# A change to a kernel

A Trainium2 kernel in Tile. Each change is traced through the code before it is run; then its result is given, and at the end why.

## The inputs

From the reference program:

~~~python
D_MODEL = 2048
BATCH = 1
SEQ = 256
DEPTH = 1
GDN_HEADS = 8
GDN_HEAD_DIM = 128
GDN_WIDTH = GDN_HEADS * GDN_HEAD_DIM
GDN_CONV = 4
GDN_CHUNK = 64
MOBA_HEADS = 8
MOBA_HEAD_DIM = 128
MOBA_WIDTH = MOBA_HEADS * MOBA_HEAD_DIM
MOBA_BLOCK = 256
MOBA_TOPK = 3
MOBA_QBLOCK = 64
ROPE_THETA = 500000.0
ROPE_DIM = MOBA_HEAD_DIM // 4
D_FF = 5632
FFN_CONV = 3
NORM_EPS = 1e-6
NEG_INF = -1e30
IN_SPLITS = (3 * GDN_WIDTH, GDN_HEADS, GDN_HEADS, GDN_WIDTH, 3 * MOBA_WIDTH, D_MODEL, D_MODEL)
IN_DIM = sum(IN_SPLITS)
MIX_WIDTH = D_MODEL
POOL_WIDTH = MIX_WIDTH // 2
RWKV_WIDTH = MIX_WIDTH - POOL_WIDTH
POOL_WINDOWS = (2, 4, 8, 16)
N_POOL_GROUPS = len(POOL_WINDOWS)
POOL_GROUP = POOL_WIDTH // N_POOL_GROUPS
HEAD_SIZE = 64
N_RWKV_HEADS = RWKV_WIDTH // HEAD_SIZE
D_DECAY_LORA = 64
D_AAA_LORA = 64
D_MV_LORA = 32
D_GATE_LORA = 160
D_FF_2 = 4 * D_MODEL
D_PLE = 256
GN_EPS = 64e-5
SHIFT_WIDTH = 3 * RWKV_WIDTH + D_DECAY_LORA + D_AAA_LORA + D_GATE_LORA
def setup_inputs(seed=0):
    out = dict(first_inputs(seed))
    for name, value in second_inputs(seed + 1).items():
        if name != "x":
            out[name + "_2"] = value
    return out
def setup_inputs(seed=0):
    import zlib
    import numpy as np
    out = dict(_drawn_inputs(seed))
    spreads = {}
    factors = {'ln1': 3.78,
     'gdn_norm': 6.972,
     'ln2': 3.351,
     'ffn_conv_bias': 6.657,
     'attn_norm_2': 3.914,
     'k_k_2': 59.2,
     'k_a_2': 3.153,
     'gn_g_2': 60.472,
     'gn_b_2': 63.992,
     'mlp_norm_2': 12.21,
     'ple_norm_2': 200.0,
     'final_norm_2': 21.348,
     'pool_scale_2': 3.318,
     'p_2': 8.0,
     'w_ple_gate_2': 8.0,
     'w_ple_proj_2': 8.0}
    for name, (base, spread) in spreads.items():
        noise = np.random.default_rng([zlib.crc32(name.encode()), seed]).standard_normal(out[name].shape)
        drawn = base * np.exp(spread * noise) if base else spread * noise
        out[name] = jnp.asarray(drawn.astype(out[name].dtype))
    for name, factor in factors.items():
        out[name] = (out[name] * factor).astype(out[name].dtype)
    return out
~~~

## The kernel

This version passes the check below. Parts that the changes do not touch are left out, as marked.

~~~python
import math
from contextlib import ExitStack
import numpy as np
import concourse.bass as bass
import concourse.tile as tile
from concourse import mybir
from concourse._compat import with_exitstack
F32 = mybir.dt.float32
F32R = mybir.dt.float32r
I32 = mybir.dt.int32
AF = mybir.ActivationFunctionType
ALU = mybir.AluOpType
AX = mybir.AxisListType
T = 256
D = 2048
KT = 16
KC = 2
NEG = -1e30
WINDOWS = (2, 4, 8, 16)
def _const_tables():
    p = np.arange(128)[:, None]
    f = np.arange(128)[None, :]
    t0, t1, t2 = [], [], []
    def add(tables, name, a):
        for t in tables:
            t.append((name, np.broadcast_to(a, (128, a.shape[1])).astype(np.float32)))
# ... lines 27 to 37 left out
    add([t1], "freq", np.tile(inv, 8)[:, None])
    add([t1], "sgn", np.tile(np.repeat([-1.0, 1.0], 16), 4)[:, None])
# ... lines 40 to 51 left out
        out.append((np.ascontiguousarray(np.concatenate([a for _, a in tab], axis=1)), cols))
    return out
CONSTS = _const_tables()
_t0 = float(np.float32(np.round(2 * math.pi * 2 ** 6) / 2 ** 6))
_t1 = float(np.round((2 * math.pi - _t0) * 2 ** 20) / 2 ** 20)
TWO_PI = (_t0, _t1, float(np.float32(2 * math.pi - _t0 - _t1)))
PI_LO = 3.1415925
PARAMS = [
# ... lines 60 to 64 left out
PROW, NROW = {}, []
for _i, _ps in enumerate(PARAMS):
    _o = 0
    for _n, _r in _ps:
        PROW[_n] = (_i, _o)
        _o += _r
    NROW.append(_o)
NPT = [-(-r // 128) for r in NROW]
def lockstep(gens):
    gens = list(gens)
    while gens:
        gens = [g for g in gens if next(g, gens) is not gens]
def flat(ap):
    names = " ".join(f"a{i}" for i in range(len(ap.shape)))
    return ap.rearrange(f"{names} -> ({names})")
@with_exitstack
def two_blocks_kernel(ctx: ExitStack, tc: tile.TileContext, I: dict, out: bass.AP, dbg=None):
    nc = tc.nc
    dbg = dbg or {}
    cpool = ctx.enter_context(tc.tile_pool(name="cpool", bufs=1))
    wraw = ctx.enter_context(tc.tile_pool(name="wraw", bufs=3))
    whi = ctx.enter_context(tc.tile_pool(name="whi", bufs=3))
    wlo = ctx.enter_context(tc.tile_pool(name="wlo", bufs=3))
    tmp = ctx.enter_context(tc.tile_pool(name="tmp", bufs=2))
    dram = ctx.enter_context(tc.tile_pool(name="dram", bufs=1, space=bass.MemoryType.DRAM))
    phase = ExitStack()
    quad = phase.enter_context(tc.tile_pool(name="quad", bufs=1))
    pp = ctx.enter_context(tc.tile_pool(name="pp", bufs=2, space=bass.MemoryType.PSUM))
    ps = ctx.enter_context(tc.tile_pool(name="ps", bufs=4, space=bass.MemoryType.PSUM))
    act, mm = nc.scalar.activation, nc.tensor.matmul
    tt, stt, ts = nc.vector.tensor_tensor, nc.vector.scalar_tensor_tensor, nc.vector.tensor_scalar
    tabs = {}
    def load_consts(i, pool, queue):
        a, cols = CONSTS[i]
        t = pool.tile([128, a.shape[1]], F32, tag=f"C{i}", name=f"C{i}", bufs=1)
        queue.dma_start(t, I[f"consts{i}"])
        for name, (o, w) in cols.items():
            tabs[name] = t[:, o:o + w]
    PT = [(quad, cpool)[i].tile([128, NPT[i] * 128], F32, tag=f"PT{i}", name=f"PT{i}") for i in range(2)]
    x = cpool.tile([128, KT, T], F32, tag="x", name="x")
    def c(name, lo=0, hi=128):
        return tabs[name][lo:hi]
    load_consts(0, cpool, nc.sync)
    ident, one = c("ident"), c("one")
    def prm(name, i, lo=0, hi=128, n=1):
        t, o = PROW[name]
        return PT[t][lo:hi, o + i:o + i + n]
    cnt = [0]
    def nm(s):
        cnt[0] += 1
        return f"{s}_{cnt[0]}"
    def Q(i, dt=F32, shape=(128, 4, T), name="q"):
        return quad.tile(list(shape), dt, tag=f"Q{i}", name=nm(name))
    def tm(tag, F, dt=F32, bufs=2, p=128, pool=None):
        shape = [p] + (list(F) if isinstance(F, (tuple, list)) else [F])
        return (pool or tmp).tile(shape, dt, tag=tag, name=nm(tag), bufs=bufs)
    def wk(tag, F, dt=F32, bufs=2, p=128):
        return tm(tag, F, dt, bufs, p, quad)
    def psum(F=512, p=128):
        shape = [p] + (list(F) if isinstance(F, (tuple, list)) else [F])
        return ps.tile(shape, F32, tag="ps", name=nm("ps"))
    def dump(name, ap):
        if name in dbg:
            nc.sync.dma_start(dbg[name], ap)
    xtok = [[Q(4 * i + q, shape=(128, 512), name="xtok") for q in range(4)] for i in range(2)]
    stq = [Q(8 + i, shape=(128, NPT[i], 128), name="stage") for i in range(2)]
    def load_param(name, rows, queue):
        t, o = PROW[name]
        src = flat(I[name])
        full = src.shape[0] // 128
        r = 0
        while r < full:
            g = o + r
            n = min(full - r, 128 - g % 128)
            queue.dma_start(stq[t][g % 128:g % 128 + n, g // 128],
                            src[r * 128:(r + n) * 128].rearrange("(a b) -> a b", b=128))
            r += n
        rem = src.shape[0] - full * 128
        if rem:
            g = o + full
            queue.dma_start(stq[t][g % 128:g % 128 + 1, g // 128, :rem], src[full * 128:].rearrange("(a b) -> a b", a=1))
    def place_params(t, i, n):
        pt = psum()
        nc.tensor.transpose(pt[:, :n], stq[t][:n, i], ident[:n, :n])
        act(PT[t][:, i * 128:i * 128 + n], pt[:, :n], AF.Copy)
    def other_params():
        t, o = PROW["mu_shift_2"]
        nc.gpsimd.memset(stq[1][:, (o + 26) // 128], 0.0)
        for ps_ in PARAMS:
            for name, rows in ps_:
                if name != "gdn_conv":
                    load_param(name, rows, nc.sync)
        for t in range(2):
            for i in range(NPT[t]):
                place_params(t, i, min(128, NROW[t] - 128 * i))
    ln_rows = tm("nacc", (2, T), bufs=1)[:16, 0, :128]
    nc.scalar.dma_start(ln_rows, I["ln1"].rearrange("o (a b) -> (o a) b", b=128))
    for q in range(4):
        for i in range(2):
            nc.sync.dma_start(xtok[i][q], I["x"][0, i * 128:(i + 1) * 128, q * 512:(q + 1) * 512])
    load_consts(1, quad, nc.scalar)
    load_param("gdn_conv", 96, nc.scalar)
    def rsqrt(dst, src, t):
        ts(out=t.bitcast(I32), in0=src.bitcast(I32), scalar1=1, scalar2=None, op0=ALU.logical_shift_right)
        ts(out=dst.bitcast(I32), in0=t.bitcast(I32), scalar1=-1, scalar2=0x5F3759DF, op0=ALU.mult, op1=ALU.add)
        for f in (3.0, 12.0, 768.0):
            tt(out=t, in0=dst, in1=dst, op=ALU.mult)
            tt(out=t, in0=t, in1=src, op=ALU.mult)
            stt(dst, t, -f, dst, ALU.add, ALU.mult)
        ts(out=dst, in0=dst, scalar1=-1.0 / 8192, scalar2=None, op0=ALU.mult)
    def tiny(shape):
        return tm("tiny", shape, bufs=8)
    def spread(col):
        p2 = psum()
        for i in range(2):
            mm(p2[:, i * 128:(i + 1) * 128], col[:, i:i + 1].to_broadcast([128, 128]), ident, start=(i == 0), stop=True,
               skip_group_check=True)
        rb = tm("rstd", T)
        act(rb, p2[:, :T], AF.Copy)
        return rb
    class Norm:
        def __init__(self, w, w2=None):
            self.w, self.w2 = w, w2
            self.h = cpool.tile([128, KT, T], F32R, tag="xh", name=nm("xh"))
            self.l = cpool.tile([128, KT, T], F32R, tag="xl", name=nm("xl"))
            self.acc = tm("nacc", (2, T), bufs=1)
        def square(self, j, k, add, **kw):
            if k == 0:
                act(self.acc[:, j], x[:, k], AF.Square, **kw)
            else:
                sq = tm("nsq", T, bufs=2)
                act(sq, x[:, k], AF.Square, **kw)
                add(out=self.acc[:, j], in0=self.acc[:, j], in1=sq, op=ALU.add)
        def split(self, k):
            s, w = x[:, k], self.w(k)
            act(self.h[:, k], s, AF.Identity, scale=w)
            stt(self.l[:, k], s, w, self.h[:, k].bitcast(F32), ALU.mult, ALU.subtract)
        def squares(self, k):
            self.square(0, k, nc.gpsimd.tensor_tensor)
            if self.w2 is not None:
                self.square(1, k, tt, scale=self.w2(k))
        def tile(self, k):
            self.split(k)
            self.squares(k)
        def mean(self, j):
            p = psum()
            for i in range(2):
                mm(p[:, i:i + 1], self.acc[:, j, i * 128:(i + 1) * 128], one, start=(i == 0), stop=True,
                   skip_group_check=True)
            m = tiny(2)
            ts(out=m, in0=p[:, :2], scalar1=1.0 / D, scalar2=None, op0=ALU.mult)
            return m
        def finish(self):
            m, r = self.mean(0), tiny(2)
            ts(out=m, in0=m, scalar1=1e-6, scalar2=None, op0=ALU.add)
            rsqrt(r, m, tiny(2))
            return r
        def ops(self):
            return [(self.h[:, k], self.l[:, k]) for k in range(KT)]
    def load_w(W, k0, nk, c0, ncol):
        r = wraw.tile([128, nk, ncol], F32, tag="raw", name=nm("raw"))
        nc.sync.dma_start(r, W[k0 * 128:(k0 + nk) * 128, c0:c0 + ncol].rearrange("(t p) c -> p t c", p=128))
        h = whi.tile([128, nk, ncol], F32R, tag="hi", name=nm("hi"))
        act(h, r, AF.Copy)
        l = wlo.tile([128, nk, ncol], F32R, tag="lo", name=nm("lo"))
        tt(out=l, in0=r, in1=h.bitcast(F32), op=ALU.subtract)
        return h, l
    def group(W, k0, ops, c0, widths, evac):
        nk = len(ops)
        P = pp.tile([128, 4, T], F32, tag="pp", name=nm("pp"))
        ncol = sum(widths)
        kn = max(KC, min(16, 1024 // ncol // 2 * 2))
        for kc in range(0, nk, kn):
            n = min(kn, nk - kc)
            h, l = load_w(W, k0 + kc, n, c0, ncol)
            for j in range(n):
                k = kc + j
                xh, xl = ops[k]
                o = 0
                for m, w in enumerate(widths):
                    first = k == 0 and (m % 2 == 0 or widths[m - 1] < w)
                    last = k == nk - 1
                    mm(P[:w, m], h[:, j, o:o + w], xh, start=first, stop=False, skip_group_check=True)
                    mm(P[:w, m], h[:, j, o:o + w], xl, start=False, stop=False, skip_group_check=True)
                    mm(P[:w, m], l[:, j, o:o + w], xh, start=False, stop=last, skip_group_check=True)
                    o += w
        for m, w in enumerate(widths):
            evac(m, P[:w, m])
    F4 = (128,) * 4
    def split(hi, lo, src):
        act(hi, src, AF.Copy)
        tt(out=lo, in0=src, in1=hi.bitcast(F32), op=ALU.subtract)
    pt = psum()
    nc.tensor.transpose(pt[:, :16], ln_rows, ident[:16, :16])
    ln1 = tm("fa", KT, bufs=1)
    nc.vector.tensor_copy(ln1, pt[:, :16])
    n1 = Norm(lambda k: ln1[:, k:k + 1])
    for k in range(KT):
        if k % 2 == 0:
            p = psum((2, T))
        for i in range(2):
            nc.tensor.transpose(p[:, k % 2, i * 128:(i + 1) * 128], xtok[i][k // 4][:, k % 4 * 128:k % 4 * 128 + 128], ident)
        if k % 2 == 1:
            nc.vector.tensor_copy(x[:, k - 1:k + 1], p)
            n1.split(k - 1)
            n1.split(k)
    for k in range(KT):
        n1.squares(k)
    r1 = spread(n1.finish())
    place_params(0, 0, 96)
    w_in = I["w_in"][0]
    xs = n1.ops()
    def conv_silu(dst, p, f):
        pad = tm("pad", T + 16)
        nc.gpsimd.memset(pad[:, :3], 0.0)
        tt(out=pad[:, 3:T + 3], in0=p, in1=r1, op=ALU.mult)
        a = tm("cva", T, bufs=3)
        act(a, pad[:, 3:T + 3], AF.Identity, scale=prm("gdn_conv", 72 + f))
        for j in range(3):
            stt(a, pad[:, j:j + T], prm("gdn_conv", 24 * j + f), a, ALU.mult, ALU.add)
        act(dst, a.rearrange("p (a b) -> p a b", a=2), AF.Silu)
    LO, HI = slice(0, 64), slice(64, 128)
    kq, vv = {}, {}
    def gdn_proj(half):
        kq[half] = [Q(3 * half + j, shape=(128, 2, 2, 2, 128), name="gdkq") for j in range(2)]
        vv[half] = Q(3 * half + 2, name="gdv")
        for j, part in enumerate("qkv"):
            f0 = 8 * j + 4 * half
            def ev(m, p):
                if part == "v":
                    dst = vv[half][:, m].rearrange("p (a b) -> p a b", a=2)
                else:
                    dst = kq[half][m // 2][:, m % 2, :, 1 - j]
                conv_silu(dst, p, f0 + m)
            group(w_in, 0, xs, f0 * 128, F4, ev)
    zs = {}
    def z_proj(half):
        dst = Q(6 + half, name="zs")
        zs[half] = dst
        def ev(m, p):
            t = tm("cva", T, bufs=3)
            tt(out=t, in0=p, in1=r1, op=ALU.mult)
            act(dst[:, m], t, AF.Silu)
        group(w_in, 0, xs, 3088 + half * 512, F4, ev)
    oah = [Q(8 + i, F32R, name="oah") for i in range(2)]
    oal = [Q(10 + i, F32R, name="oal") for i in range(2)]
    G = wk("G", (8, 2, 8), bufs=1)
    beta, gc, eg, kds, nbe, g, t0, t1 = (G[:, i] for i in range(8))
    def gdn_gates():
        ab = tm("cva", T, bufs=3)[:16]
        group(w_in, 0, xs, 3072, (16,), lambda m, p: tt(out=ab, in0=p, in1=r1[:16], op=ALU.mult))
        hp = tm("hp", (2, 8), bufs=1)
        nc.gpsimd.dma_start(hp[:, 0], I["gdn_a_log"][0:1, :].to_broadcast([128, 8]))
        nc.gpsimd.dma_start(hp[:, 1], I["gdn_dt_bias"][0:1, :].to_broadcast([128, 8]))
        abt = tm("abt", (2, 16), bufs=1)
        p = psum()
        for i in range(2):
            nc.tensor.transpose(p[:, i * 16:(i + 1) * 16], ab[:, i * 128:(i + 1) * 128], ident[:16, :16])
        nc.vector.tensor_copy(abt, p[:, :32].rearrange("p (a b) -> p a b", a=2))
        act(t0, abt[:, :, 0:8], AF.Exp, scale=-1.0)
        ts(out=t0, in0=t0, scalar1=1.0, scalar2=None, op0=ALU.add)
        nc.vector.reciprocal(beta, t0)
        y = tm("y8", (2, 8), bufs=1)
        tt(out=y, in0=abt[:, :, 8:16], in1=hp[:, 1:2].to_broadcast([128, 2, 8]), op=ALU.add)
        ts(out=t0, in0=y, scalar1=0.0, scalar2=None, op0=ALU.max)
        stt(t1, t0, -2.0, y, ALU.mult, ALU.add)
        act(t1, t1, AF.Exp)
        sa = tm("sa8", (2, 8), bufs=1)
        s2 = tm("s28", (2, 8), bufs=1)
        ts(out=s2, in0=t1, scalar1=2.0, scalar2=None, op0=ALU.add)
        nc.vector.reciprocal(s2, s2)
        tt(out=sa, in0=t1, in1=s2, op=ALU.mult)
        tt(out=s2, in0=sa, in1=sa, op=ALU.mult)
        ts(out=t1, in0=s2, scalar1=2.0 / 17, scalar2=2.0 / 15, op0=ALU.mult, op1=ALU.add)
        for d in (13, 11, 9, 7, 5, 3, 1):
            tt(out=t1, in0=t1, in1=s2, op=ALU.mult)
            ts(out=t1, in0=t1, scalar1=2.0 / d, scalar2=None, op0=ALU.add)
        tt(out=t1, in0=t1, in1=sa, op=ALU.mult)
        tt(out=t0, in0=t0, in1=t1, op=ALU.add)
        ea = tm("ea8", 8, bufs=1)
        act(ea, hp[:, 0], AF.Exp)
        for i in range(2):
            stt(g[:, i], t0[:, i], -1.0, ea, ALU.mult, ALU.mult)
        p = psum()
        mm(p[:, 0:16], c("upper"), g, start=True, stop=True)
        mm(p[:, 16:32], c("ones"), g, start=False, stop=True, skip_group_check=True)
        nc.vector.tensor_copy(gc, p[:, 0:16].rearrange("p (a b) -> p a b", a=2))
        act(eg, gc, AF.Exp)
        tt(out=kds, in0=p[:, 16:32].rearrange("p (a b) -> p a b", a=2), in1=gc, op=ALU.subtract)
        act(kds, kds, AF.Exp)
        stt(nbe, beta, -1.0, eg, ALU.mult, ALU.mult)
    def gdn_scales(half):
        p = psum()
        for m in range(4):
            sq = wk("E", (2, 2, 128), bufs=1)
            act(sq, kq[half][m // 2][:, m % 2], AF.Square)
            for i in range(2):
# ... lines 362 to 366 left out
        ts(out=n, in0=p[:, :16].rearrange("p (a b c) -> p a b c", a=2, b=2), scalar1=1e-6, scalar2=None, op0=ALU.add)
        F = tm("gsc", (6, 2, 4))
        rsqrt(F[:, 0:2], n, tiny((2, 2, 4)))
        rk, rq, bk, kdr, nber, egq = (F[:, i] for i in range(6))
        ts(out=rq, in0=rq, scalar1=128 ** -0.5, scalar2=None, op0=ALU.mult)
        tt(out=bk, in0=beta[:, :, hs], in1=rk, op=ALU.mult)
        tt(out=kdr, in0=kds[:, :, hs], in1=rk, op=ALU.mult)
        tt(out=nber, in0=nbe[:, :, hs], in1=rk, op=ALU.mult)
        tt(out=egq, in0=eg[:, :, hs], in1=rq, op=ALU.mult)
# ... lines 376 to 392 left out
        tt(out=mg, in0=ga.unsqueeze(2).to_broadcast([128, 2, 2, 128]), in1=pb, op=ALU.mult)
# ... lines 394 to 399 left out
        pt = psum((4, 128))
# ... lines 401 to 409 left out
    def gdn_post(h, scales, pre):
        half, m = divmod(h, 4)
        rk, rq, bk, kdr, nber, egq = scales
        KQ = kq[half][m // 2][:, m % 2]
# ... lines 414 to 424 left out
        ot = wk("e", (2, 128))
# ... lines 426 to 439 left out
        tt(out=ot[:, 1], in0=pv[:, 1], in1=qs, op=ALU.add)
# ... lines 441 to 445 left out
        ts(out=so, in0=so, scalar1=1.0 / 128, scalar2=1e-6, op0=ALU.mult, op1=ALU.add)
# ... lines 447 to 451 left out
        pt = psum()
# ... lines 453 to 459 left out
    def gdn_half(half):
        sc = gdn_scales(half)
        pre = [gdn_pre(4 * half + m, sc) for m in range(4)]
        Z = inverse16([p[0][:, 0] for p in pre], 2)
        lockstep(gdn_inverse(pre[m:m + 2], Z[:, m:m + 2]) for m in (0, 2))
        for m in (0, 2):
            lockstep(gdn_post(4 * half + m + i, sc, pre[m + i]) for i in range(2))
    def inverse16(At, n):
# ... lines 468 to 470 left out
        s1 = dram.tile([nh * n, 8 * step], F32, tag="s1", name=nm("s1"), bufs=2)
        s2 = dram.tile([2, npart, 256], F32, tag="s2", name=nm("s2"), bufs=2)
        U, Y = (wk(t, T)[:npart].rearrange("p (a b) -> p a b", a=16) for t in ("Ei", "Ei"))
# ... lines 474 to 478 left out
        for t in range(1, 16):
            w = wk("ivp", (16, 16))[:npart, :t, :t]
            tt(out=w, in0=Y[:, :t, :t], in1=U[:, :t, t:t + 1].rearrange("p a b -> p b a").to_broadcast([npart, t, t]),
               op=ALU.mult)
            nc.vector.tensor_reduce(Y[:, :t, t], w, axis=AX.X, op=ALU.add, negate=True)
        nc.sync.dma_start(s2[1], Y.rearrange("p a b -> p (a b)"))
        nc.gpsimd.tensor_copy(U, Y.rearrange("p a b -> p b a"))
        nc.sync.dma_start(s2[0], U.rearrange("p a b -> p (a b)"))
        Z = wk("Z", (nh, n, 2, 16), bufs=1)
        for j in range(2):
            s = s2[j]
            nc.sync.dma_start(Z[:, :, :, j].rearrange("p a b c -> p (a b) c"), bass.AP(tensor=s.tensor, offset=s.offset,
                                                     ap=[[16, 128], [2048, nh * n], [1, 16]]))
        return Z
    def inverse64(At, Z, tag, first=()):
        n = len(At)
        X = wk(tag, (n, 2, 64))
        nc.gpsimd.tensor_tensor(out=X.rearrange("p n j (b t) -> p (n j) b t", t=16),
                                in0=Z.rearrange("p n j t -> p (n j) t").unsqueeze(2).to_broadcast([128, 2 * n, 4, 16]),
                                in1=c("bm16").rearrange("p (b t) -> p b t", t=16).unsqueeze(1)
                                .to_broadcast([128, 2 * n, 4, 16]), op=ALU.mult)
        yield
        for w in (16, 32):
# ... lines 502 to 505 left out
            P = wk("ivp", (n, 64))
            tt(out=P, in0=pq, in1=c(f"lv{w}").unsqueeze(1).to_broadcast([128, n, 64]), op=ALU.mult)
            yield
            pd = psum((n, 2, 64))
            for i in range(n):
                for s in (LO, HI):
                    mm(pd[s, i, 1], P[s, i], X[s, i, 1], start=(i == 0), stop=True, skip_group_check=True)
                    if w == 16 or s in first:
                        mm(pd[s, i, 0], X[s, i, 1], P[s, i], start=False, stop=True, skip_group_check=True)
            if w == 32:
                return X, pd
            tt(out=X, in0=X, in1=pd, op=ALU.subtract)
            yield
    def gdn_inverse(pre, Z):
        At = [p[0][:, 0, i] for p in pre for i in range(2)]
        X, pd = yield from inverse64(At, Z.rearrange("p h n j t -> p (h n) j t"), "X", (LO,))
        tt(out=X[LO, :, 0], in0=X[LO, :, 0], in1=pd[LO, :, 0], op=ALU.subtract)
        for s in (LO, HI):
            for h in range(2):
                o = slice(2 * h, 2 * h + 2)
                tt(out=pre[h][0][s, 0, :, s], in0=X[s, o, 1], in1=pd[s, o, 1], op=ALU.subtract)
        yield
        pq = psum((4, 64))
        for i in range(4):
            mm(pq[HI, i], At[i][LO, HI], X[LO, i, 0], start=(i == 0), stop=True, skip_group_check=True)
        P = wk("ivp", (4, 64))
        act(P[HI], pq[HI], AF.Copy)
        yield
        pd = psum((4, 64))
        for i in range(4):
            mm(pd[LO, i], P[HI, i], At[i][HI, HI], start=(i == 0), stop=True, skip_group_check=True)
        for h in range(2):
            act(pre[h][0][LO, 0, :, HI], pd[LO, 2 * h:2 * h + 2], AF.Copy, scale=-1.0)
        yield
    rope = tm("nacc", (2, T), bufs=1)[:32]
    posi = tm("nsq", T, dt=I32, bufs=2)[:32]
    nc.gpsimd.dma_start(posi, I["positions"][0:1, :].to_broadcast([32, T]))
    ang = tm("cva", T, bufs=3)[:32]
    nc.vector.tensor_copy(ang, posi)
    ts(out=ang, in0=ang, scalar1=c("freq", 0, 32), scalar2=None, op0=ALU.mult)
    for j, shift in ((0, 0.25), (1, 0.0)):
        n = tm("cva", T, bufs=3)[:32]
        ts(out=n, in0=ang, scalar1=1.0 / (2 * math.pi), scalar2=shift, op0=ALU.mult, op1=ALU.add)
        ts(out=n, in0=n, scalar1=12582912.0, scalar2=None, op0=ALU.add)
        ts(out=n, in0=n, scalar1=12582912.0, scalar2=None, op0=ALU.subtract)
        r = rope[:, j]
        stt(r, n, -TWO_PI[0], ang, ALU.mult, ALU.add)
        for part in TWO_PI[1:]:
            stt(r, n, -part, r, ALU.mult, ALU.add)
        if j == 0:
            ts(out=r, in0=r, scalar1=math.pi / 2, scalar2=None, op0=ALU.add)
        ts(out=r, in0=r, scalar1=PI_LO, scalar2=-PI_LO, op0=ALU.min, op1=ALU.max)
        act(r, r, AF.Sin)
    ts(out=rope[:, 1], in0=rope[:, 1], scalar1=c("sgn", 0, 32), scalar2=None, op0=ALU.mult)
    def rotate(d):
        sh = tm("cva", T, bufs=3)[:32]
        nc.vector.stream_shuffle(sh, d, [(i + 16) % 32 for i in range(32)])
        nc.gpsimd.tensor_tensor(out=d, in0=d, in1=rope[:, 0], op=ALU.mult)
        nc.gpsimd.tensor_tensor(out=sh, in0=sh, in1=rope[:, 1], op=ALU.mult)
        nc.gpsimd.tensor_tensor(out=d, in0=d, in1=sh, op=ALU.add)
    qb = {}
    def attn_proj(half):
        qb[half] = [Q((12, 0)[half] + j, name="qb") for j in range(3)]
        for j in range(3):
            dst = qb[half][j]
            def ev(m, p):
                tt(out=dst[:, m], in0=p, in1=r1, op=ALU.mult)
                if j < 2:
                    rotate(dst[:32, m])
            group(w_in, 0, xs, 4112 + 1024 * j + 512 * half, F4, ev)
    obh, obl = {}, {}
    def attn_head(h):
# ... lines 578 to 585 left out
        s = wk("A", (4, 128))
        tt(out=s[:, 0:4:2], in0=p[:, 0:4:2], in1=c("amask").unsqueeze(1).to_broadcast([128, 2, 128]), op=ALU.add)
        act(s[:, 1], p[:, 1], AF.Copy)
        mx, sm = tiny(2), tiny(2)
        rng = ((0, 0, 1), (1, 1, 3))
        for i, a, b in rng:
            nc.vector.tensor_reduce(mx[:, i:i + 1], s[:, a:b], axis=AX.XY, op=ALU.max)
        ts(out=mx, in0=mx, scalar1=-(128 ** -0.5), scalar2=None, op0=ALU.mult)
        for i, a, b in rng:
            act(s[:, a:b], s[:, a:b], AF.Exp, scale=128 ** -0.5, bias=mx[:, i:i + 1], accum_out=sm[:, i:i + 1])
        nc.vector.reciprocal(sm, sm)
        for i, a, b in rng:
            ts(out=s[:, a:b], in0=s[:, a:b], scalar1=sm[:, i:i + 1], scalar2=None, op0=ALU.mult)
        pt, pv = psum((4, 128)), psum((4, 128))
        for j in range(3):
            nc.tensor.transpose(pt[:, j], s[:, j], ident)
        for i in range(2):
            nc.tensor.transpose(pv[:, i], v[:, i * 128:(i + 1) * 128], ident)
        pT, vT = wk("X", (3, 128)), wk("ivp", (2, 128))
        nc.vector.tensor_copy(pT, pt[:, :3])
        act(vT, pv[:, :2], AF.Copy)
        po = psum()
        mm(po[:, :128], vT[:, 0], pT[:, 0], start=True, stop=True)
        mm(po[:, 128:T], vT[:, 0], pT[:, 1], start=False, stop=False, skip_group_check=True)
        mm(po[:, 128:T], vT[:, 1], pT[:, 2], start=False, stop=True, skip_group_check=True)
        split(obh[half][:, m], obl[half][:, m], po[:, :T])
    gdn_proj(0)
    gdn_gates()
    other_params()
    z_proj(0)
    gdn_half(0)
    gdn_proj(1)
    z_proj(1)
    gdn_half(1)
    attn_proj(0)
    for h in range(4):
        attn_head(h)
    attn_proj(1)
    for h in range(4, 8):
        attn_head(h)
    sg = {}
    def gate(col, j):
        dst = sg[j] = Q(7, name="sg")
        def ev(m, p):
            t = tm("cva", T, bufs=3)
            tt(out=t, in0=p, in1=r1, op=ALU.mult)
            act(dst[:, m], t, AF.Sigmoid)
        group(w_in, 0, xs, col + 512 * j, F4, ev)
    def pairs(hs, ls):
        return [(h[:, m], l[:, m]) for h, l in zip(hs, ls) for m in range(4)]
    mg, mh, ml = {}, {}, {}
    oab = pairs(oah, oal)
    for j in range(4):
        gate(7184, j)
        mg[j] = Q((12, 13, 14, 15)[j], name="mg")
        group(I["w_branch_a"][0], 0, oab, 512 * j, F4,
              lambda m, p: tt(out=mg[j][:, m], in0=p, in1=sg[j][:, m], op=ALU.mult))
    obb = pairs([obh[i] for i in range(2)], [obl[i] for i in range(2)])
    for j in range(4):
        gate(9232, j)
        mh[j] = Q((8, 9, 10, 11)[j], F32R, name="mh")
        def ev(m, p):
            if m == 0:
                ml[j] = Q((0, 1, 2, 3)[j], F32R, name="ml")
            t = tm("cva", T, bufs=3)
            tt(out=t, in0=p, in1=sg[j][:, m], op=ALU.mult)
            tt(out=t, in0=t, in1=mg[j][:, m], op=ALU.add)
            split(mh[j][:, m], ml[j][:, m], t)
        group(I["w_branch_b"][0], 0, obb, 512 * j, F4, ev)
    def residual(W, k0, ops, norm=None, each=None):
        for j in range(4):
            def ev(m, p):
                k = 4 * j + m
                tt(out=x[:, k], in0=x[:, k], in1=p, op=ALU.add)
                if norm is not None:
                    norm.tile(k)
            group(W, k0, ops, 512 * j, F4, ev)
    n2 = Norm(lambda k: prm("ln2", k))
    residual(I["w_out"][0], 0, pairs([mh[j] for j in range(4)], [ml[j] for j in range(4)]), n2)
    r2 = spread(n2.finish())
    for k in range(KT):
        dump(f"x1_{k}", x[:, k])
    RING = ((4, 5), (6, 7), (12, 13), (14, 15), (8, 9), (10, 11), (0, 1))
    w_up, w_down = I["w_up"][0], I["w_down"][0]
    hid = {}
    xs = n2.ops()
    def conv3(p, f):
        pad = tm("pad", T + 16)
        nc.gpsimd.memset(pad[:, :2], 0.0)
        tt(out=pad[:, 2:T + 2], in0=p, in1=r2, op=ALU.mult)
        a = tm("cva", T, bufs=3)
        act(a, pad[:, 2:T + 2], AF.Identity, scale=prm("ffn_conv", 176 + f), bias=prm("ffn_conv_bias", f))
        for j in range(2):
            stt(a, pad[:, j:j + T], prm("ffn_conv", 88 * j + f), a, ALU.mult, ALU.add)
        return a
    def up1(i):
        sgq = Q(2 + i % 2, name="sgq")
        group(w_up, 0, xs, 512 * i, F4, lambda m, p: act(sgq[:, m], conv3(p, 4 * i + m), AF.Silu))
        hh, hl = (Q(s, F32R, name="hid") for s in RING[i % 7])
        hid[i] = (hh, hl)
        def ev(m, p):
            a = conv3(p, 44 + 4 * i + m)
            tt(out=a, in0=a, in1=sgq[:, m], op=ALU.mult)
            split(hh[:, m], hl[:, m], a)
        group(w_up, 0, xs, 5632 + 512 * i, F4, ev)
    def hidden(a, b):
        return pairs([hid[i][0] for i in range(a, b)], [hid[i][1] for i in range(a, b)])
    n3 = Norm(lambda k: fa[:, k:k + 1], lambda k: prm("final_norm", k))
    fa = tm("fa", KT, bufs=1)
    tt(out=fa, in0=prm("final_norm", 0, n=KT), in1=prm("attn_norm_2", 0, n=KT), op=ALU.mult)
# ... lines 696 to 706 left out
    quad = phase.enter_context(tc.tile_pool(name="mix", bufs=1))
    r3 = n3.finish()
    m4, r4 = n3.mean(1), tiny(2)
    tt(out=m4, in0=m4, in1=r3, op=ALU.mult)
    tt(out=m4, in0=m4, in1=r3, op=ALU.mult)
    ts(out=m4, in0=m4, scalar1=1e-6, scalar2=None, op0=ALU.add)
    rsqrt(r4, m4, tiny(2))
    tt(out=r4, in0=r4, in1=r3, op=ALU.mult)
    r4 = spread(r4)
    r3 = spread(r3)
    xs = n3.ops()
# ... lines 718 to 722 left out
    ts(out=omu, in0=prm("mu_shift_2", 0, n=27), scalar1=-1.0, scalar2=1.0, op0=ALU.mult, op1=ALU.add)
    oka = tm("oka", 8, bufs=1)
    ts(out=oka, in0=prm("k_a_2", 0, n=8), scalar1=-1.0, scalar2=1.0, op0=ALU.mult, op1=ALU.add)
    def shift(dst, p, f, n=128):
        pad = tm("pad", T + 16)[:n]
        nc.gpsimd.memset(pad[:, :1], 0.0)
        tt(out=pad[:, 1:T + 1], in0=p, in1=r4[:n], op=ALU.mult)
        t = tm("cva", T, bufs=3)[:n]
        act(t, pad[:, 1:T + 1], AF.Identity, scale=omu[:n, f:f + 1])
        stt(dst, pad[:, :T], prm("mu_shift_2", f, 0, n), t, ALU.mult, ALU.add)
    lt = [wk("Ei", T), wk("Ei", T), wk("dl0", (2, T), bufs=1)[:, 0]]
    def ev_lora(m, p):
        n = (128, 128, 32)[m]
        shift(lt[m][:n], p, 24 + m, n)
        if m == 0:
            act(lt[m][:64], lt[m][:64], AF.Tanh)
        else:
            act(lt[m][:n], lt[m][:n], AF.Sigmoid)
    group(w_in2, 0, xs, 4096, (128, 128, 32), ev_lora)
    load_consts(2, quad, nc.sync)
    LW, GW, GV = ([wk(t, (4, 128), bufs=4).rearrange("p a b -> p (a b)") for _ in range(2)] for t in ("L0", "L0", "L1"))
    for q in range(2):
        cols = slice(512 * q, 512 * q + 512)
        for t, lo, hi, src in ((LW, 0, 64, I["w_up_2"][0, :, cols]), (LW, 64, 128, I["a_up_2"][0, :, cols]),
                               (GW, 0, 128, I["g_up_2"][0, 0:128, cols]), (GV, 0, 32, I["g_up_2"][0, 128:160, cols])):
# ... lines 748 to 764 left out
    def rkv_proj(half):
        for j in range(3):
            f0 = 8 * j + 4 * half
            def ev(m, p):
                rkv[j, half, m] = wk(f"v{half}{m}" if j == 2 else f"rk{j}{m}", T, bufs=1)
                shift(rkv[j, half, m], p, f0 + m)
            group(w_in2, 0, xs, 1024 + 128 * f0, F4, ev)
    two = c("bones")[:, 0:128:64]
    def head_sums(p, m, src):
        for i in range(2):
            o = 4 * m + 2 * i
            mm(p[:, o:o + 2], src[:, i * 128:(i + 1) * 128], two, start=(m == i == 0), stop=True, skip_group_check=True)
    def head_spread(p, f, start=True):
        for i in range(2):
            for j, s in enumerate((LO, HI)):
                mm(p[s, i * 128:(i + 1) * 128], f[:, 2 * i + j:2 * i + j + 1].to_broadcast([128, 64]), ident,
                   start=(start and i == 0), stop=True, skip_group_check=True)
    rwh, rwl = [], []
    sides = ((LO, 0, LO, HI), (HI, 1, HI, LO))
    def c4(ap):
        return ap.rearrange("p (a b) -> p a b", a=4)
# ... lines 786 to 793 left out
        ts(out=n, in0=p[:, :16], scalar1=1e-24, scalar2=None, op0=ALU.max)
# ... lines 795 to 802 left out
    def rwkv_pre1(half, m, spread, pre):
# ... lines 804 to 807 left out
        E = wk("E", (4, 65))
# ... lines 809 to 813 left out
        PC = wk("PC", (4, 1), bufs=4)
# ... lines 815 to 817 left out
        L = [wk("L0", (4, 128), bufs=4), wk("L1", (4, 128), bufs=4)]
        BK = wk("BK", (4, 128))
# ... lines 820 to 830 left out
        GB = wk("GB", (4, 128), bufs=4)
# ... lines 832 to 850 left out
        SV = wk("SV", (4, 2, 64), bufs=4)
# ... lines 852 to 856 left out
        tt(out=v, in0=v, in1=pb[:, :T], op=ALU.mult)
# ... lines 858 to 860 left out
        pt = psum((4, 128))
        for i in range(4):
            nc.tensor.transpose(pt[:, i], bh[:, i], ident)
        BT = wk("BT", (4, 128), bufs=4)
# ... lines 865 to 867 left out
    def rwkv_inverse(m, pre, Z):
        GB = pre[2]
        X, pd = yield from inverse64([GB[:, i] for i in range(4)], Z[:, m], ("X", "BK")[m % 2])
        for s in (LO, HI):
            tt(out=GB[s, :, s], in0=X[s, :, 1], in1=pd[s, :, 1], op=ALU.subtract)
        yield
    def rwkv_chunk(j, pre, y):
        PC, L, GB, SV, BT = pre
# ... lines 876 to 878 left out
        R = wk("R", 64, bufs=4)
# ... lines 880 to 909 left out
        ts(out=n, in0=p[:, :16], scalar1=1.0 / 64, scalar2=64e-5, op0=ALU.mult, op1=ALU.add)
# ... lines 911 to 924 left out
    def rwkv_inverses(pre):
        Z = inverse16([p[2] for p in pre], 4)
        lockstep(rwkv_inverse(m, pre[m], Z) for m in range(4))
    def rwkv_chunks(half, pre):
        for j in range(4):
            for m in range(4):
                rwkv_chunk(j, pre[m], sw[4 * half + m])
    def pool_half(q):
        dh = [tm("nacc", (2, T), F32R, bufs=1), wk("dh", (2, T), F32R, bufs=1)]
        dl = [wk(f"dl{g}", (2, T), F32R, bufs=1) for g in range(2)]
        def ev(m, p):
            g, o = divmod(m, 2)
            win = WINDOWS[2 * q + g]
            u = tm("pad", T + 16)
            nc.gpsimd.memset(u[:, :16], 0.0)
            tt(out=u[:, 16:], in0=p, in1=r4, op=ALU.mult)
            s, w = u, 1
            while w < win:
                s2 = tm("pool", T + 16, bufs=2)
                nc.gpsimd.memset(s2[:, :16], 0.0)
                nc.gpsimd.tensor_tensor(out=s2[:, 16:], in0=s[:, 16:], in1=s[:, 16 - w:T + 16 - w], op=ALU.add)
                s, w = s2, 2 * w
            e = s[:, 16:32]
            tt(out=e, in0=e, in1=c(f"pc{win}"), op=ALU.mult)
            tt(out=e, in0=e, in1=u[:, 16:32], op=ALU.subtract)
            e = s[:, 32:]
            stt(e, e, 1.0 / win, u[:, 32:], ALU.mult, ALU.subtract)
            split(dh[g][:, o], dl[g][:, o], s[:, 16:])
        group(w_in2, 0, xs, 512 * q, F4, ev)
        for g in range(2):
            def ev2(m, p):
                f = 4 * q + 2 * g + m
                sc, hi = prm("pool_scale_2", f), dh[g][:, m]
                act(hi, p, AF.Copy, scale=sc)
                stt(dl[g][:, m], p, sc, hi.bitcast(F32), ALU.mult, ALU.subtract)
            ops = [(dh[g][:, i], dl[g][:, i]) for i in range(2)]
            group(I["pool_w_2"][0, 2 * q + g], 0, ops, 0, (128, 128), ev2)
        residual(I["w_out_2"][0], 4 * q, [(dh[g][:, i], dl[g][:, i]) for g in range(2) for i in range(2)])
    rkv_proj(0)
# ... lines 964 to 976 left out
    residual(I["w_out_2"][0], 12, list(zip(rwh[4:], rwl[4:])), n5)
    r5 = spread(n5.finish())
    for k in range(KT):
        dump(f"x4_{k}", x[:, k])
    phase.close()
    phase = ExitStack()
    quad = phase.enter_context(tc.tile_pool(name="ff2", bufs=1))
    xs = n5.ops()
    hid = {}
    w_up, w_down = I["w_ffn_up_2"][0], I["w_ffn_down_2"][0]
    ptok = Q(0, shape=(128, 2, T), name="ptok")
    nc.gpsimd.dma_start(ptok, I["p_2"][0, 0].rearrange("(a p) b -> p a b", p=128))
    peh, pel = wk("peh", (2, T), F32R, bufs=1), wk("pel", (2, T), F32R, bufs=1)
    pt = psum((2, T))
    for j in range(2):
        for i in range(2):
            nc.tensor.transpose(pt[:, j, i * 128:(i + 1) * 128], ptok[:, i, j * 128:(j + 1) * 128], ident)
    split(peh, pel, pt)
    pe = [(peh[:, j], pel[:, j]) for j in range(2)]
    def up2(i):
        hh, hl = (Q(s, F32R, name="hid") for s in (2 * (i % 7), 2 * (i % 7) + 1))
        hid[i] = (hh, hl)
        def ev(m, p):
            t = tm("cva", T, bufs=3)
            tt(out=t, in0=p, in1=r5, op=ALU.mult)
            stt(t, t, 0.0, t, ALU.max, ALU.mult)
            split(hh[:, m], hl[:, m], t)
        group(w_up, 0, xs, 512 * i, F4, ev)
    n6 = Norm(lambda k: prm("ple_norm_2", k))
    for i in range(16):
        up2(i)
        if i % 4 == 0 and i:
            residual(w_down, 4 * (i - 4), hidden(i - 4, i))
    residual(w_down, 48, hidden(12, 16), n6)
    for k in range(KT):
        dump(f"x5_{k}", x[:, k])
    r6 = spread(n6.finish())
    xs = n6.ops()
    pr = [Q(4 + j, name="pr") for j in range(4)]
    for j in range(4):
        group(I["w_ple_proj_2"][0], 0, pe, 512 * j, F4, lambda m, p: act(pr[j][:, m], p, AF.Copy))
    acc = tm("nacc", (2, T), bufs=1)
    ot = {}
    for j in range(4):
        xo = Q((8, 9)[j % 2], name="xo")
        def ev(m, p):
            k = 4 * j + m
            t = tm("cva", T, bufs=3)
            tt(out=t, in0=p, in1=r6, op=ALU.mult)
            act(t, t, AF.Sigmoid)
            tt(out=t, in0=t, in1=pr[j][:, m], op=ALU.mult)
            tt(out=x[:, k], in0=x[:, k], in1=t, op=ALU.add)
            act(xo[:, m], x[:, k], AF.Identity, scale=prm("final_norm_2", k))
            sq = acc[:, 0] if k == 0 else tm("nsq", T, bufs=2)
            act(sq, x[:, k], AF.Square)
            if k:
                nc.gpsimd.tensor_tensor(out=acc[:, 0], in0=acc[:, 0], in1=sq, op=ALU.add)
        group(I["w_ple_gate_2"][0], 0, xs, 512 * j, F4, ev)
        for i in range(2):
            pt = psum((4, 128))
            for m in range(4):
                nc.tensor.transpose(pt[:, m], xo[:, m, i * 128:(i + 1) * 128], ident)
            o = ot[i, j] = wk(f"ot{i}{j}", 512, bufs=1)
            nc.vector.tensor_copy(o, pt.rearrange("p a b -> p (a b)"))
    p = psum()
    for i in range(2):
        mm(p[:, i:i + 1], acc[:, 0, i * 128:(i + 1) * 128], one, start=(i == 0), stop=True, skip_group_check=True)
    n, rf = tiny(2), tiny(2)
    ts(out=n, in0=p[:, :2], scalar1=1.0 / D, scalar2=1e-6, op0=ALU.mult, op1=ALU.add)
    rsqrt(rf, n, tiny(2))
    for i in range(2):
        for j in range(4):
            o = ot[i, j]
            if j % 2:
                act(o, o, AF.Copy, scale=rf[:, i:i + 1])
            else:
                ts(out=o, in0=o, scalar1=rf[:, i:i + 1], scalar2=None, op0=ALU.mult)
            (nc.sync, nc.scalar)[i].dma_start(out[0, i * 128:(i + 1) * 128, 512 * j:512 * (j + 1)], o)
    phase.close()
_INS = ["x", "positions", "ln1", "w_in", "gdn_conv", "gdn_a_log", "gdn_dt_bias", "gdn_norm", "w_branch_a",
        "w_branch_b", "w_out", "ln2", "w_up", "ffn_conv", "ffn_conv_bias", "w_down", "final_norm", "p_2",
        "attn_norm_2", "w_in_2", "mu_shift_2", "pool_w_2", "pool_scale_2", "w0_2", "w_up_2", "a0_2", "a_up_2",
        "g_up_2", "k_k_2", "k_a_2", "r_k_2", "gn_g_2", "gn_b_2", "w_out_2", "mlp_norm_2", "w_ffn_up_2",
        "w_ffn_down_2", "ple_norm_2", "w_ple_gate_2", "w_ple_proj_2", "final_norm_2"]
_OUTS = [((1, 256, 2048), "float32")]
def kernel(**inputs):
    import concourse.bacc as _bacc
    from concourse.bass_utils import run_bass_kernel_spmd as _run
    nc = _bacc.Bacc("TRN2", target_bir_lowering=False, num_devices=1)
    arrays, I = {}, {}
    def give(name, a):
        arrays[f"in_{name}_dram"] = a
        I[name] = nc.dram_tensor(f"in_{name}_dram", a.shape, mybir.dt.from_np(a.dtype), kind="ExternalInput").ap()
    for name in _INS:
        give(name, np.ascontiguousarray(inputs[name]))
    for i, (a, _) in enumerate(CONSTS):
        give(f"consts{i}", a)
    out = nc.dram_tensor("out_0_dram", _OUTS[0][0], F32, kind="ExternalOutput").ap()
# ... lines 1075 to 1079 left out
~~~

## The check

Each version is built for the chip and then run in the instruction-level simulator with its race detector on. The run must end, and the outputs must be finite and agree with the reference within bounds. A version can fail by a data race, a semaphore race, a deadlock, NaN or inf, wrong values, a read of memory that it has not written, or a refusal by the build. The simulator fills memory that was never written with NaN and refuses most reads of bytes that still belong to an earlier tile. Tile gives a tile its slot at its first write; tiles of one tag take their slots in the order in which the code first writes them, while other ready work may be reordered; a deadlock over slots is found when the kernel is built.

## Change 1, to the kernel above

~~~diff
--- before.py
+++ after.py
@@ -126,7 +126,7 @@
     def dump(name, ap):
         if name in dbg:
             nc.sync.dma_start(dbg[name], ap)
-    xtok = [[Q(4 * i + q, shape=(128, 512), name="xtok") for q in range(4)] for i in range(2)]
+    xtok = [[Q((3, 4, 5, 6, 7, 12, 13, 14)[4 * i + q], shape=(128, 512), name="xtok") for q in range(4)] for i in range(2)]
     stq = [Q(8 + i, shape=(128, NPT[i], 128), name="stage") for i in range(2)]
     def load_param(name, rows, queue):
         t, o = PROW[name]
@@ -229,13 +229,15 @@
         l = wlo.tile([128, nk, ncol], F32R, tag="lo", name=nm("lo"))
         tt(out=l, in0=r, in1=h.bitcast(F32), op=ALU.subtract)
         return h, l
-    def group(W, k0, ops, c0, widths, evac):
+    def group(W, k0, ops, c0, widths, evac, before=None):
         nk = len(ops)
         P = pp.tile([128, 4, T], F32, tag="pp", name=nm("pp"))
         ncol = sum(widths)
         kn = max(KC, min(16, 1024 // ncol // 2 * 2))
         for kc in range(0, nk, kn):
             n = min(kn, nk - kc)
+            if before is not None:
+                before(kc)
             h, l = load_w(W, k0 + kc, n, c0, ncol)
             for j in range(n):
                 k = kc + j
@@ -259,19 +261,22 @@
     ln1 = tm("fa", KT, bufs=1)
     nc.vector.tensor_copy(ln1, pt[:, :16])
     n1 = Norm(lambda k: ln1[:, k:k + 1])
-    for k in range(KT):
-        if k % 2 == 0:
-            p = psum((2, T))
-        for i in range(2):
-            nc.tensor.transpose(p[:, k % 2, i * 128:(i + 1) * 128], xtok[i][k // 4][:, k % 4 * 128:k % 4 * 128 + 128], ident)
-        if k % 2 == 1:
-            nc.vector.tensor_copy(x[:, k - 1:k + 1], p)
-            n1.split(k - 1)
-            n1.split(k)
-    for k in range(KT):
-        n1.squares(k)
-    r1 = spread(n1.finish())
-    place_params(0, 0, 96)
+    r1 = None
+    def place_x(k):
+        p = psum((2, T))
+        for j in range(2):
+            o = (k + j) % 4 * 128
+            for i in range(2):
+                nc.tensor.transpose(p[:, j, i * 128:(i + 1) * 128], xtok[i][k // 4][:, o:o + 128], ident)
+        nc.vector.tensor_copy(x[:, k:k + 2], p)
+        for j in range(2):
+            n1.split(k + j)
+    def finish_n1():
+        nonlocal r1
+        for k in range(KT):
+            n1.squares(k)
+        r1 = spread(n1.finish())
+        place_params(0, 0, 96)
     w_in = I["w_in"][0]
     xs = n1.ops()
     def conv_silu(dst, p, f):
@@ -295,8 +300,10 @@
                     dst = vv[half][:, m].rearrange("p (a b) -> p a b", a=2)
                 else:
                     dst = kq[half][m // 2][:, m % 2, :, 1 - j]
+                if r1 is None:
+                    finish_n1()
                 conv_silu(dst, p, f0 + m)
-            group(w_in, 0, xs, f0 * 128, F4, ev)
+            group(w_in, 0, xs, f0 * 128, F4, ev, place_x if r1 is None else None)
     zs = {}
     def z_proj(half):
         dst = Q(6 + half, name="zs")
@@ -537,26 +544,6 @@
         for h in range(2):
             act(pre[h][0][LO, 0, :, HI], pd[LO, 2 * h:2 * h + 2], AF.Copy, scale=-1.0)
         yield
-    rope = tm("nacc", (2, T), bufs=1)[:32]
-    posi = tm("nsq", T, dt=I32, bufs=2)[:32]
-    nc.gpsimd.dma_start(posi, I["positions"][0:1, :].to_broadcast([32, T]))
-    ang = tm("cva", T, bufs=3)[:32]
-    nc.vector.tensor_copy(ang, posi)
-    ts(out=ang, in0=ang, scalar1=c("freq", 0, 32), scalar2=None, op0=ALU.mult)
-    for j, shift in ((0, 0.25), (1, 0.0)):
-        n = tm("cva", T, bufs=3)[:32]
-        ts(out=n, in0=ang, scalar1=1.0 / (2 * math.pi), scalar2=shift, op0=ALU.mult, op1=ALU.add)
-        ts(out=n, in0=n, scalar1=12582912.0, scalar2=None, op0=ALU.add)
-        ts(out=n, in0=n, scalar1=12582912.0, scalar2=None, op0=ALU.subtract)
-        r = rope[:, j]
-        stt(r, n, -TWO_PI[0], ang, ALU.mult, ALU.add)
-        for part in TWO_PI[1:]:
-            stt(r, n, -part, r, ALU.mult, ALU.add)
-        if j == 0:
-            ts(out=r, in0=r, scalar1=math.pi / 2, scalar2=None, op0=ALU.add)
-        ts(out=r, in0=r, scalar1=PI_LO, scalar2=-PI_LO, op0=ALU.min, op1=ALU.max)
-        act(r, r, AF.Sin)
-    ts(out=rope[:, 1], in0=rope[:, 1], scalar1=c("sgn", 0, 32), scalar2=None, op0=ALU.mult)
     def rotate(d):
         sh = tm("cva", T, bufs=3)[:32]
         nc.vector.stream_shuffle(sh, d, [(i + 16) % 32 for i in range(32)])
@@ -613,6 +600,26 @@
     gdn_gates()
     other_params()
     z_proj(0)
+    rope = tm("nacc", (2, T), bufs=1)[:32]
+    posi = tm("nsq", T, dt=I32, bufs=2)[:32]
+    nc.gpsimd.dma_start(posi, I["positions"][0:1, :].to_broadcast([32, T]))
+    ang = tm("cva", T, bufs=3)[:32]
+    nc.vector.tensor_copy(ang, posi)
+    ts(out=ang, in0=ang, scalar1=c("freq", 0, 32), scalar2=None, op0=ALU.mult)
+    for j, shift in ((0, 0.25), (1, 0.0)):
+        n = tm("cva", T, bufs=3)[:32]
+        ts(out=n, in0=ang, scalar1=1.0 / (2 * math.pi), scalar2=shift, op0=ALU.mult, op1=ALU.add)
+        ts(out=n, in0=n, scalar1=12582912.0, scalar2=None, op0=ALU.add)
+        ts(out=n, in0=n, scalar1=12582912.0, scalar2=None, op0=ALU.subtract)
+        r = rope[:, j]
+        stt(r, n, -TWO_PI[0], ang, ALU.mult, ALU.add)
+        for part in TWO_PI[1:]:
+            stt(r, n, -part, r, ALU.mult, ALU.add)
+        if j == 0:
+            ts(out=r, in0=r, scalar1=math.pi / 2, scalar2=None, op0=ALU.add)
+        ts(out=r, in0=r, scalar1=PI_LO, scalar2=-PI_LO, op0=ALU.min, op1=ALU.max)
+        act(r, r, AF.Sin)
+    ts(out=rope[:, 1], in0=rope[:, 1], scalar1=c("sgn", 0, 32), scalar2=None, op0=ALU.mult)
     gdn_half(0)
     gdn_proj(1)
     z_proj(1)
@@ -1015,43 +1022,53 @@
     pr = [Q(4 + j, name="pr") for j in range(4)]
     for j in range(4):
         group(I["w_ple_proj_2"][0], 0, pe, 512 * j, F4, lambda m, p: act(pr[j][:, m], p, AF.Copy))
-    acc = tm("nacc", (2, T), bufs=1)
-    ot = {}
-    for j in range(4):
-        xo = Q((8, 9)[j % 2], name="xo")
+    acc = tm("nacc", (2, T), bufs=1)[:, 0]
+    ot = [wk(f"ot{i}", D, bufs=1) for i in range(2)]
+    parts = ((0, 4), (4, 4), (8, 4), (12, 2), (14, 2))
+    sums = []
+    for g, (k0, nk) in enumerate(parts):
+        xo = Q((8, 9)[g % 2], name="xo")
         def ev(m, p):
-            k = 4 * j + m
+            k = k0 + m
             t = tm("cva", T, bufs=3)
             tt(out=t, in0=p, in1=r6, op=ALU.mult)
             act(t, t, AF.Sigmoid)
-            tt(out=t, in0=t, in1=pr[j][:, m], op=ALU.mult)
+            tt(out=t, in0=t, in1=pr[k // 4][:, k % 4], op=ALU.mult)
             tt(out=x[:, k], in0=x[:, k], in1=t, op=ALU.add)
             act(xo[:, m], x[:, k], AF.Identity, scale=prm("final_norm_2", k))
-            sq = acc[:, 0] if k == 0 else tm("nsq", T, bufs=2)
+            sq = acc if k == 0 else tm("nsq", T, bufs=2)
             act(sq, x[:, k], AF.Square)
-            if k:
-                nc.gpsimd.tensor_tensor(out=acc[:, 0], in0=acc[:, 0], in1=sq, op=ALU.add)
-        group(I["w_ple_gate_2"][0], 0, xs, 512 * j, F4, ev)
+            if k == 0 or k >= 14:
+                sums.append(sq)
+            else:
+                nc.gpsimd.tensor_tensor(out=acc, in0=acc, in1=sq, op=ALU.add)
+        group(I["w_ple_gate_2"][0], 0, xs, 128 * k0, (128,) * nk, ev)
+        if g == len(parts) - 1:
+            p = psum()
+            for i in range(2):
+                for n, sq in enumerate(sums):
+                    mm(p[:, i:i + 1], sq[:, i * 128:(i + 1) * 128], one, start=(i == n == 0), stop=(n == len(sums) - 1),
+                       skip_group_check=True)
+            n, rf = tiny(2), tiny(2)
+            ts(out=n, in0=p[:, :2], scalar1=1.0 / D, scalar2=1e-6, op0=ALU.mult, op1=ALU.add)
+            rsqrt(rf, n, tiny(2))
         for i in range(2):
             pt = psum((4, 128))
-            for m in range(4):
+            for m in range(nk):
                 nc.tensor.transpose(pt[:, m], xo[:, m, i * 128:(i + 1) * 128], ident)
-            o = ot[i, j] = wk(f"ot{i}{j}", 512, bufs=1)
-            nc.vector.tensor_copy(o, pt.rearrange("p a b -> p (a b)"))
-    p = psum()
-    for i in range(2):
-        mm(p[:, i:i + 1], acc[:, 0, i * 128:(i + 1) * 128], one, start=(i == 0), stop=True, skip_group_check=True)
-    n, rf = tiny(2), tiny(2)
-    ts(out=n, in0=p[:, :2], scalar1=1.0 / D, scalar2=1e-6, op0=ALU.mult, op1=ALU.add)
-    rsqrt(rf, n, tiny(2))
-    for i in range(2):
-        for j in range(4):
-            o = ot[i, j]
-            if j % 2:
+            o, src = ot[i][:, 128 * k0:128 * (k0 + nk)], pt[:, :nk].rearrange("p a b -> p (a b)")
+            if g < len(parts) - 1:
+                nc.vector.tensor_copy(o, src)
+            else:
+                ts(out=o, in0=src, scalar1=rf[:, i:i + 1], scalar2=None, op0=ALU.mult)
+    for j, (a, b) in enumerate(((0, 512), (512, 1024), (1024, 1536), (1536, D))):
+        for i in range(2):
+            o = ot[i][:, a:min(b, 128 * parts[-1][0])]
+            if i == 0:
                 act(o, o, AF.Copy, scale=rf[:, i:i + 1])
             else:
                 ts(out=o, in0=o, scalar1=rf[:, i:i + 1], scalar2=None, op0=ALU.mult)
-            (nc.sync, nc.scalar)[i].dma_start(out[0, i * 128:(i + 1) * 128, 512 * j:512 * (j + 1)], o)
+            nc.sync.dma_start(out[0, i * 128:(i + 1) * 128, a:b], ot[i][:, a:b])
     phase.close()
 _INS = ["x", "positions", "ln1", "w_in", "gdn_conv", "gdn_a_log", "gdn_dt_bias", "gdn_norm", "w_branch_a",
         "w_branch_b", "w_out", "ln2", "w_up", "ffn_conv", "ffn_conv_bias", "w_down", "final_norm", "p_2",
~~~

### Trace

1. Hunks, in order.
- `xtok` moves from tags Q0..Q7 to Q3..Q7 and Q12..Q14; the shape is still (128, 512).
- `group` gains `before`, called with `kc` ahead of each `load_w`.
- The x transposes, copies and splits become `place_x(k)`; squares, `spread` and `place_params(0, 0, 96)` become `finish_n1`, with `r1 = None` first.
- `gdn_proj` passes `place_x` while `r1 is None`; its `ev` calls `finish_n1`.
- The `rope` block (tags nacc, nsq, cva) moves after `z_proj(0)`.
- The tail has five parts instead of four, `ot` becomes two [128, 2048] tiles, the last two squares reach the sum through PE, the last part is scaled straight from PSUM, and all output DMAs use sync.

2. xtok tags. `(3, 4, 5, 6, 7, 12, 13, 14)[4 * i + q]` has eight distinct entries for indices 0..7, none being 8 or 9, which `stq` holds. The first group's evacuation writes `kq[0]`, tags Q0 and Q1, and `vv[0]`, Q2, none held by xtok. The next users are zs[0] on Q6, gdn_proj(1) on Q3..Q5, zs[1] on Q7 and qb[0] on Q12..Q14. All come after the first group in code, so their slot waits point backward to the transposes. Each xtok tile needs 2 KiB in a tag already sized to 4 KiB, so space does not grow.

3. Does `before(kc)` cover every k? For F4, ncol = 512 and `1024 // 512 // 2 * 2` = 2, so kn = 2 and kc = 0, 2, ..., 14.
- kc = 0: offsets are 0 and 128 from `xtok[i][0]`; `x[:, 0:2]` is written and splits 0 and 1 follow; the matmuls then read ops[0] and ops[1].
- kc = 6: `k // 4` = 1, offsets 256 and 384, which are x columns 768..1023 and so tiles 6 and 7.
- kc = 14: tile 3, offsets 256 and 384.

Each `xs` entry is therefore written under `n1.h` and `n1.l` before its first matmul. `xs = n1.ops()` only makes access patterns, so making it before the writes is harmless.

4. Could the interleaving make a slot cycle? P lives in `pp` (2 buffers of 4 KiB, four banks), while place_x uses `ps` (4 one-bank buffers). Each place_x bank is freed by its VectorE copy, which waits on four transposes and nothing from the weights. A weight slot is freed by matmuls of an earlier kc, which need only earlier place_x results. Every wait points backward in code. Transposes and accumulating matmuls interleave on PE but target different banks, so P's has_written bits are untouched by the transposes; P's start flags are set only at k = 0, m = 0 and m = 2, one per bank.

5. When is r1 set? `nonlocal r1` binds the kernel-level `r1 = None`. At j = 0 the call argument is evaluated with r1 None, giving place_x. After all matmuls, `ev(0, ...)` calls `finish_n1()`, whose squares read x[:, 0..15], all written by then. It sets r1, then writes `PT[0][:, 0:96]`; only afterwards does `conv_silu` read r1 and `prm("gdn_conv", ...)`. At m = 1 r1 is set, so nothing repeats, and at j = 1 the argument is None. Does the later place_params read the right staging bytes? The gdn_conv load into `stq[0]` precedes it in code, and other_params, which loads the remaining rows, comes later. `ident` and `one` are set earlier.

6. nacc has one buffer: `ln_rows`, then `n1.acc`, then `rope`. ln_rows is read by its transpose before the group; n1.acc is first written in finish_n1 and last read in mean(0); rope is first written after z_proj(0). The printed calls between those, gdn_gates and other_params, use no nacc. The next user is n2.acc, after attn_proj(1), the last rotate. Order of tag use matches code order.

7. The rope block's other tags: `ang` and the two `n` tiles take three cva buffers, exactly `bufs=3`; the first needs no release before the third. z_proj's cva tiles are freed by their Silu. `rotate` looks up rope only when attn_proj runs, which is after. Its loop leaves j = 1 and r, n, ang bound at kernel level; the printed functions between bind their own j. "freq" and "sgn" live in quad, still open. The block closes.

8. Tail parts: (0,4), (4,4), (8,4), (12,2), (14,2) cover k = 0..15. For nk = 2, ncol = 256, kn = 4, raw is 4 × 256 × 4 = 4096 bytes, the same as 2 × 512 × 4. m = 0 has start at k = 0; m = 1 shares its bank and overwrites because the bit was cleared. `pr[k // 4][:, k % 4]` for k = 12..15 gives pr[3], 0..3. Did a name break? `g` now rebinds gdn's g, but gdn_gates has finished building; k0 and nk are read by `ev` inside the same iteration.

9. xo: tags 8, 9, 8, 9, 8. For g = 4 the slot waits for g = 2's transposes, which are earlier. With nk = 2 only xo[:, 0:2] is written and only those are transposed; `pt[:, :nk]` reads only the two written blocks, so no unwritten PSUM is read.

10. Sum of squares. acc receives k = 0, then adds for k = 1..13. sums = [acc, sq14, sq15]. nsq has two buffers: sq14 takes sq12's and sq15 takes sq13's, both freed by GpSimd adds. No nsq is asked for after sq15, so holding both does not block. The matmuls into one bank are:
- i = 0, n = 0: start True, clears the bank's bits and writes column 0; n = 1, 2 accumulate there.
- i = 1, n = 0: `i == n == 0` is False, and column 1's bit is clear, so it overwrites; n = 1, 2 accumulate. At i = 1, n = 1 the chain is `1 == 1 == 0`, False, so no second clear.

The Trainium skill's PSUM page gives this as a valid idiom: one first_mm in the bank, groups on disjoint columns. The sum is complete: 14 squares in acc plus two. Later `n, rf = tiny(2), tiny(2)` rebinds n after the loop.

11. Scaling. For g = 0..3 the raw transposes go to ot columns 0..1791. For g = 4, `ts` reads one PSUM tensor with an SBUF [128, 1] scalar rf[:, i:i+1] and writes fp32 SBUF columns 1792..2047; this is a legal VectorE operand set. rf is written before, in the same iteration. In the last loop the limit is `min(b, 1792)`: ranges 0..512, 512..1024, 1024..1536, 1536..1792. Is any column scaled twice or missed? 1792..2047 is scaled once by ts, and the rest once by ACT (i = 0) or VectorE (i = 1). The DMA for j = 3 reads 1536..2047, fully written and tracked by Tile. Every output element is sent once.

12. Space for ot: eight tags of 2 KiB were 16 KiB; two of 8 KiB are 16 KiB. No growth.

13. Weighing. No step led to a fault. The riskiest new accesses are the three-term column sums in one bank, closed by `start=(i == n == 0)`, and the just-in-time reads of xs, closed by kn = 2 matching place_x's pair. The omitted lines are mostly untouched function bodies. The forecast is a pass.

Verdict before the run: it passes the check (chance of passing: 91 in 100).

### Result

The version passed the check.

## Why change 1 passed

A near version deadlocked:

~~~text
DeadlockException: Deadlock detected!
Tile pad_89_563 (needed by I-564, InstMemset from kernel.py::284) is waiting for a slot of tag 'pad' of pool 'tmp' (bufs=2); all of that tag's slots are held by pad_85_545, pad_87_554.
Tile pool_3143_22979 (needed by I-22980, InstMemset from kernel.py::951) is waiting for a slot of tag 'pool' of pool 'tmp' (bufs=2); all of that tag's slots are held by pool_3139_22957, pool_3141_22968.
Tile nacc_16_115 (needed by I-471, InstActivation from kernel.py::193) is waiting for a slot of tag 'nacc' of pool 'tmp' (bufs=1); all of that tag's slots are held by nacc_22_121.
[cut]
~~~

From that version to this one (the hunks that bear on the fault; one other is left out):

~~~diff
--- before.py
+++ after.py
@@ -545,24 +545,4 @@
             act(pre[h][0][LO, 0, :, HI], pd[LO, 2 * h:2 * h + 2], AF.Copy, scale=-1.0)
         yield
-    rope = tm("nacc", (2, T), bufs=1)[:32]
-    posi = tm("nsq", T, dt=I32, bufs=2)[:32]
-    nc.gpsimd.dma_start(posi, I["positions"][0:1, :].to_broadcast([32, T]))
-    ang = tm("cva", T, bufs=3)[:32]
-    nc.vector.tensor_copy(ang, posi)
-    ts(out=ang, in0=ang, scalar1=c("freq", 0, 32), scalar2=None, op0=ALU.mult)
-    for j, shift in ((0, 0.25), (1, 0.0)):
-        n = tm("cva", T, bufs=3)[:32]
-        ts(out=n, in0=ang, scalar1=1.0 / (2 * math.pi), scalar2=shift, op0=ALU.mult, op1=ALU.add)
-        ts(out=n, in0=n, scalar1=12582912.0, scalar2=None, op0=ALU.add)
-        ts(out=n, in0=n, scalar1=12582912.0, scalar2=None, op0=ALU.subtract)
-        r = rope[:, j]
-        stt(r, n, -TWO_PI[0], ang, ALU.mult, ALU.add)
-        for part in TWO_PI[1:]:
-            stt(r, n, -part, r, ALU.mult, ALU.add)
-        if j == 0:
-            ts(out=r, in0=r, scalar1=math.pi / 2, scalar2=None, op0=ALU.add)
-        ts(out=r, in0=r, scalar1=PI_LO, scalar2=-PI_LO, op0=ALU.min, op1=ALU.max)
-        act(r, r, AF.Sin)
-    ts(out=rope[:, 1], in0=rope[:, 1], scalar1=c("sgn", 0, 32), scalar2=None, op0=ALU.mult)
     def rotate(d):
         sh = tm("cva", T, bufs=3)[:32]
@@ -621,4 +601,24 @@
     other_params()
     z_proj(0)
+    rope = tm("nacc", (2, T), bufs=1)[:32]
+    posi = tm("nsq", T, dt=I32, bufs=2)[:32]
+    nc.gpsimd.dma_start(posi, I["positions"][0:1, :].to_broadcast([32, T]))
+    ang = tm("cva", T, bufs=3)[:32]
+    nc.vector.tensor_copy(ang, posi)
+    ts(out=ang, in0=ang, scalar1=c("freq", 0, 32), scalar2=None, op0=ALU.mult)
+    for j, shift in ((0, 0.25), (1, 0.0)):
+        n = tm("cva", T, bufs=3)[:32]
+        ts(out=n, in0=ang, scalar1=1.0 / (2 * math.pi), scalar2=shift, op0=ALU.mult, op1=ALU.add)
+        ts(out=n, in0=n, scalar1=12582912.0, scalar2=None, op0=ALU.add)
+        ts(out=n, in0=n, scalar1=12582912.0, scalar2=None, op0=ALU.subtract)
+        r = rope[:, j]
+        stt(r, n, -TWO_PI[0], ang, ALU.mult, ALU.add)
+        for part in TWO_PI[1:]:
+            stt(r, n, -part, r, ALU.mult, ALU.add)
+        if j == 0:
+            ts(out=r, in0=r, scalar1=math.pi / 2, scalar2=None, op0=ALU.add)
+        ts(out=r, in0=r, scalar1=PI_LO, scalar2=-PI_LO, op0=ALU.min, op1=ALU.max)
+        act(r, r, AF.Sin)
+    ts(out=rope[:, 1], in0=rope[:, 1], scalar1=c("sgn", 0, 32), scalar2=None, op0=ALU.mult)
     gdn_half(0)
     gdn_proj(1)
~~~

The easiest break is tag `nacc`, which has `bufs=1` and is shared by `ln_rows`, `n1.acc` and `rope`. Change 1 delays the first write of `n1.acc` into `finish_n1`, which runs inside the first evacuation of `gdn_proj(0)`. What keeps it right is that `rope = tm("nacc", (2, T), bufs=1)[:32]` and its writes now stand after `z_proj(0)`. So `n1.acc` is written, read by `mean(0)` and freed before `rope` takes the slot.

In the near version the rope block stood before the call of `gdn_proj(0)`. The `tile()` call of `n1.acc` came earlier, yet `rope` was written first and took the slot. Its last readers are the `rotate` calls, whose operand is `dst` after a multiply by `r1`, and `r1` needs `n1.acc`. The message shows this cycle: `nacc_16_115`, needed by I-471, an activation, waits for the slot held by `nacc_22_121`. Counting the `nm` calls gives `ln_rows` number 11, `n1.acc` 16 and `rope` 22, so these are `n1.acc` and `rope`. The `pad` wait fits as a consequence, since `conv_silu` needs `r1`; the `pool` wait is likely one too.

The deciding rule, slot at first write in code order, comes from the stated check. In the kernel before change 1, `n1.squares(k)` and `spread(n1.finish())` ran ahead of the rope block, which protected the old place.

On a chip. No chip run of this version is shown, and a pass in the simulator leaves that open.

The trace in hindsight. Step 6 decided it: it orders `ln_rows`, `n1.acc` and `rope` by first write and last read, and the near version breaks exactly that order. Two details are false, and neither touches the verdict. Step 2 says that the first group's evacuation writes `vv[0]`; that group writes only `kq[0]`, and `vv[0]` is written by the third group, for part "v". Step 8 says that `ev` reads `nk`; it reads only `k0`, while `nk` is read by the `group` call and the transposes of the same iteration. Recounted: kn = 2 for F4 and 4 for two widths, 14 squares in `acc` plus two more, columns 0..1791 scaled in the last loop and 1792..2047 from PSUM, 16 KiB for `ot` before and after.

Step 6's "The next user is n2.acc" rests partly on left-out lines of `gdn_scales`, `gdn_pre`, `gdn_post`, `inverse16`, `inverse64` and `attn_head`. Step 13 ranked the column sums and the reads of `xs` as riskiest, while the near run points to `nacc`. The pass settles the slot-order doubts of steps 2, 4, 6, 7, 9 and 10 for the build.

To carry over. When a change delays the first write of a tile in a `bufs=1` tag, list every tile of that tag by first write, not by `tile()` call. Check that no long-lived one whose readers depend on the delayed tile is now written before it.
